# A change to a kernel

A Trainium2 kernel in Tile. Each change is traced through the code before it is run; then its result is given, and at the end why.

## The reference

~~~python
import numpy as np
def setup_inputs():
    batch, channels, d, h, w = (8, 32, 32, 32, 32)
    kernel_size = 2
    return {'x': np.random.randn(batch, channels, d, h, w).astype(np.float32), 'kernel_size': kernel_size}
def reference(x: np.ndarray, kernel_size: int) -> np.ndarray:
    batch, channels, d, h, w = x.shape
    out_d = d // kernel_size
    out_h = h // kernel_size
    out_w = w // kernel_size
    result = np.zeros((batch, channels, out_d, out_h, out_w), dtype=np.float32)
    for i in range(out_d):
        for j in range(out_h):
            for k in range(out_w):
                d_s = i * kernel_size
                h_s = j * kernel_size
                w_s = k * kernel_size
                window = x[:, :, d_s:d_s + kernel_size, h_s:h_s + kernel_size, w_s:w_s + kernel_size].copy()
                result[:, :, i, j, k] = np.mean(window, axis=(-3, -2, -1))
    return result
import numpy as _np_drawn
_drawn = setup_inputs
def setup_inputs():
    _np_drawn.random.seed(59819582)
    return _drawn()
~~~

## The kernel

This version passes the check below.

~~~python
from contextlib import ExitStack
import concourse.bass as bass
import concourse.tile as tile
from concourse import bass_utils, mybir
from concourse._compat import with_exitstack
F32 = mybir.dt.float32
KF = 256
@with_exitstack
def pool_rows(
    ctx: ExitStack,
    tc: tile.TileContext,
    x: bass.AP,
    kernel_size: int,
    out: bass.AP,
):
    nc = tc.nc
    assert kernel_size == 2, "only kernel_size == 2 supported"
    B, C, D, H, W = x.shape
    P = nc.NUM_PARTITIONS
    assert (B * C, D, H, W) == (2 * P, 32, 32, 32)
    add = mybir.AluOpType.add
    xf = x.rearrange("b c d h w -> (b c d h w)")
    of = out.rearrange("b c d h w -> (b c d h w)")
    regions = []
    done = 0
    for pairs in (31, 1):
        n = P * pairs
        regions.append((
            xf[done * 8 * KF:(done + n) * 8 * KF].rearrange("(p f) -> p f", p=P),
            of[done * KF:(done + n) * KF].rearrange("(p f) -> p f", p=P)))
        done += n
    assert done == B * C * D // 2
    pool = ctx.enter_context(tc.tile_pool(name="ring", bufs=1))
    ring = pool.tile([P, 160 * KF], F32, name="ring")
    obuf = pool.tile([P, 32 * KF], F32, name="obuf")
    dummy = pool.tile([P, 1], F32, name="dummy")
    plan = [
        (0, 0, 64, 0),
        (0, 64, 32, 64),
        (0, 96, 32, 96),
        (0, 128, 32, 128),
        (0, 160, 32, 0),
        (0, 192, 32, 32),
        (0, 224, 24, 64),
        (1, 0, 8, 88),
    ]
    stores = [
        (0, 0, 24),
        (0, 24, 7),
        (1, 0, 1),
    ]
    column = [sum((31, 1)[:r]) for r in range(2)]
    def pool_unit(buf, o0, kb):
        od = kb // 8
        a = buf.rearrange("p (o dd e) -> p o dd e", o=od, dd=2)
        b = buf[:, :od * 1024]
        first = nc.vector.tensor_add(
            out=b.rearrange("p (o e) -> p o e", o=od), in0=a[:, :, 0], in1=a[:, :, 1])
        tc.keep_in_program_order(first)
        bv = b.rearrange("p (e ww) -> p e ww", ww=2)
        c = buf[:, od * 1024:od * 1536]
        nc.vector.tensor_add(out=c, in0=bv[:, :, 0], in1=bv[:, :, 1])
        cv = c.rearrange("p (j hh k) -> p j hh k", hh=2, k=16)
        nc.vector.tensor_tensor_reduce(
            out=obuf[:, o0 * KF:(o0 + od) * KF].rearrange("p (j k) -> p j k", k=16),
            in0=cv[:, :, 0], in1=cv[:, :, 1],
            scale=0.125, scalar=0.0, op0=add, op1=add, accum_out=dummy[:, :],
        )
    for r, k0, kb, r0 in plan:
        nc.sync.dma_start(
            out=ring[:, r0 * KF:(r0 + kb) * KF],
            in_=regions[r][0][:, k0 * KF:(k0 + kb) * KF])
        for o in range(0, kb, 32):
            n = min(kb - o, 32)
            pool_unit(ring[:, (r0 + o) * KF:(r0 + o + n) * KF],
                      column[r] + (k0 + o) // 8, n)
    for r, k0, kb in stores:
        c = column[r] + k0
        nc.sync.dma_start(
            out=regions[r][1][:, k0 * KF:(k0 + kb) * KF],
            in_=obuf[:, c * KF:(c + kb) * KF],
        )
def kernel_body(tc: tile.TileContext, x: bass.AP, kernel_size: int, out: bass.AP):
    nc = tc.nc
    pool_rows(tc, x, kernel_size, out)
    tc.close()
    tc.compile()
    blocks = nc.main_func.blocks
    opening, program = blocks[0].instructions, blocks[tc.starting_block_idx].instructions
    load = next(i for i in program if isinstance(i, mybir.InstDMACopy))
    assert load.engine == nc.sync.engine
    barrier = next(
        n for n, i in enumerate(opening)
        if i.engine == load.engine and isinstance(i, mybir.InstDrain))
    program.remove(load)
    opening.insert(barrier, load)
    closing = blocks[-1].instructions
    stores = [
        i for i in program
        if isinstance(i, mybir.InstDMACopy) and "out_" in i.outs[0].memref]
    kept = [u.id for i in stores for u in i.sync_info.on_update]
    final = next(
        i for i in closing
        if i.engine == nc.sync.engine and isinstance(i, mybir.InstDrain))
    waits = {w.id: w for w in final.sync_info.on_wait}
    closing[closing.index(final)] = mybir.InstDrain(
        name=final.name, engine=final.engine, ins=[], outs=[], is_reset_sema=False,
        sync_info=mybir.SyncInfo(
            on_wait=[w for n, w in waits.items() if n not in kept], on_update=[]))
    reset = next(
        n for n, i in enumerate(closing)
        if isinstance(i, mybir.InstDrain) and i.is_reset_sema)
    first, stop = closing[reset].reset_range_start, closing[reset].reset_range_stop
    assert isinstance(closing[reset + 1], mybir.InstISA)
    while len(closing) > reset:
        closing.pop()
    n = first
    while n < stop:
        m = n
        while m < stop and m not in kept:
            m += 1
        if m > n:
            closing.append(mybir.InstDrain(
                name=nc.get_next_instruction_name(), engine=nc.gpsimd.engine, ins=[], outs=[],
                is_reset_sema=True, reset_range_start=n, reset_range_stop=m))
            nc.gpsimd.sem_clear(range(n, m))
        n = m + 1
    for n in kept:
        w = waits[n]
        closing.append(mybir.InstEventSemaphore(
            name=nc.get_next_instruction_name(), engine=nc.sync.engine, ins=[], outs=[],
            sync_info=mybir.SyncInfo(
                on_wait=[w],
                on_update=[mybir.SyncUpdate(
                    sync_type="semaphore", id=n, ant_name=w.ant_name,
                    update_mode="sem-sub-imm", update_value=w.wait_value)])))
_INS = ['x', 'kernel_size']
_OUTS = [((8, 32, 16, 16, 16), 'float32')]
_NUMBERS = {'kernel_size': 2}
def kernel(**inputs):
    import numpy as _np
    import concourse.bacc as _bacc
    import concourse.tile as _tile
    from concourse import mybir as _mybir
    from concourse.bass_utils import run_bass_kernel_spmd as _run
    nc = _bacc.Bacc("TRN2", target_bir_lowering=False, num_devices=1)
    arrays, args = {}, []
    for name in _INS:
        if name in _NUMBERS:
            args.append(_NUMBERS[name])
            continue
        a = _np.ascontiguousarray(inputs[name])
        if a.dtype.kind in "iu":
            a = a.astype(_np.int64)
        arrays[f"in_{name}_dram"] = a
        args.append(nc.dram_tensor(f"in_{name}_dram", a.shape, _mybir.dt.from_np(a.dtype), kind="ExternalInput").ap())
    for i, (shape, dtype) in enumerate(_OUTS):
        dt = _mybir.dt.from_np(_np.dtype(dtype))
        args.append(nc.dram_tensor(f"out_{i}_dram", shape, dt, kind="ExternalOutput").ap())
    with _tile.TileContext(nc) as tc:
        kernel_body(tc, *args)
    r = _run(nc, [arrays], core_ids=[0])
    got = tuple(r.results[0][f"out_{i}_dram"] for i in range(len(_OUTS)))
    return got[0]
~~~

## The check

Each version is built for the chip and then run in the instruction-level simulator with its race detector on. The run must end, and the outputs must be finite and agree with the reference within bounds. A version can fail by a data race, a semaphore race, a deadlock, NaN or inf, wrong values, a read of memory that it has not written, or a refusal by the build. The simulator fills memory that was never written with NaN and refuses most reads of bytes that still belong to an earlier tile. Tile gives a tile its slot at its first write; tiles of one tag take their slots in the order in which the code first writes them, while other ready work may be reordered; a deadlock over slots is found when the kernel is built.

## Change 1, to the kernel above

~~~diff
--- before.py
+++ after.py
@@ -23,7 +23,7 @@
     of = out.rearrange("b c d h w -> (b c d h w)")
     regions = []
     done = 0
-    for pairs in (31, 1):
+    for pairs in (16, 16):
         n = P * pairs
         regions.append((
             xf[done * 8 * KF:(done + n) * 8 * KF].rearrange("(p f) -> p f", p=P),
@@ -35,21 +35,25 @@
     obuf = pool.tile([P, 32 * KF], F32, name="obuf")
     dummy = pool.tile([P, 1], F32, name="dummy")
     plan = [
-        (0, 0, 64, 0),
+        (0, 0, 32, 0),
+        (0, 32, 32, 32),
         (0, 64, 32, 64),
         (0, 96, 32, 96),
-        (0, 128, 32, 128),
-        (0, 160, 32, 0),
-        (0, 192, 32, 32),
-        (0, 224, 24, 64),
-        (1, 0, 8, 88),
+        (1, 0, 32, 128),
+        (1, 32, 32, 0),
+        (1, 64, 16, 32),
+        (1, 80, 16, 48),
+        (1, 96, 16, 64),
+        (1, 112, 8, 80),
+        (1, 120, 8, 88),
     ]
     stores = [
-        (0, 0, 24),
-        (0, 24, 7),
-        (1, 0, 1),
+        (nc.scalar, 0, 0, 16),
+        (nc.sync, 1, 0, 12),
+        (nc.sync, 1, 12, 3),
+        (nc.sync, 1, 15, 1),
     ]
-    column = [sum((31, 1)[:r]) for r in range(2)]
+    column = [sum((16, 16)[:r]) for r in range(2)]
     def pool_unit(buf, o0, kb):
         od = kb // 8
         a = buf.rearrange("p (o dd e) -> p o dd e", o=od, dd=2)
@@ -74,9 +78,9 @@
             n = min(kb - o, 32)
             pool_unit(ring[:, (r0 + o) * KF:(r0 + o + n) * KF],
                       column[r] + (k0 + o) // 8, n)
-    for r, k0, kb in stores:
+    for queue, r, k0, kb in stores:
         c = column[r] + k0
-        nc.sync.dma_start(
+        queue.dma_start(
             out=regions[r][1][:, k0 * KF:(k0 + kb) * KF],
             in_=obuf[:, c * KF:(c + kb) * KF],
         )
~~~

### Trace

1. Hunks in order.
- `for pairs in (16, 16)`: region bounds in `xf` and `of`.
- `plan`: 8 loads become 11, with new ring offsets.
- `stores`: 3 become 4, the first on `nc.scalar`.
- `column`: bases become 0 and 16.
- Store loop: `queue.dma_start`. It touches DMA semaphores and, indirectly, the `kept` rewrite in `kernel_body`.

2. Regions. For pairs=16, n = 128*16 = 2048. Region 0 takes `xf[0:2048*2048]`, region 1 `xf[2048*2048:4096*2048]`, where 8*KF = 2048 elements is one pair of 32x32 planes. After both, done = 4096, and the assert wants 256*32//2 = 4096. Each partition holds 16 pairs, so 128*KF input elements and 16*KF output elements. A pair yields 16*16 = 256 = KF outputs, so input and output splits match.

3. Plan coverage. Region 0: k0 = 0, 32, 64, 96 with kb 32 reaches 128. Region 1: 0-32, 32-64, 64-80, 80-96, 96-112, 112-120, 120-128. Both cover exactly 128 and neither overruns. Output columns by `column[r] + (k0 + o) // 8`: region 0 gives 0, 4, 8, 12; region 1 gives 16, 20, 24, 26, 28, 30, 31, with widths 4, 4, 2, 2, 2, 1, 1. The 32 columns of `obuf` are each written once.

4. Ring slots. Loads L0 to L4 occupy 0-32, 32-64, 64-96, 96-128, 128-160, the whole 160*KF tile and no more. L5 goes to 0-32, L6 to 32-48, L7 to 48-64, L8 to 64-80, L9 to 80-88, L10 to 88-96. Could a reload land before the old data is consumed? L5 overlaps unit 0's accesses, L6 and L7 unit 1's, L8 to L10 unit 2's. They are slices of one tracked tile, so Tile puts waits on the Vector reads and in-place writes. No later loads overlap one another. Footprint is unchanged, so no space sum is due.

5. Unit shapes. kb=32: od=4, `a` is [P,4,2,1024], `b` 4096 elements, `c` is 4096:6144 inside 8192. kb=16: od=2, `b` 2048, `c` 2048:3072 inside 4096. kb=8: od=1, `b` 1024, `c` 1024:1536 inside 2048. For kb=16, `cv` has 1024/32 = 32 j rows of 16, so 512 outputs, equal to 2*KF. For kb=8 it is 16 rows, 256 outputs. Does the in-place first add overwrite unread input? Element (o,e) is written at 1024*o+e, while pending reads sit at 2048*o+e or above, so only a current or consumed element is hit. The Trainium skill's VectorE page gives `tensor_tensor` no two-port mode, so the split-half order does not arise. The second add reads `b` and writes the disjoint `c`. This closes.

6. Stores. (0,0,16) reads columns 0-15; (1,0,12) columns 16-27; (1,12,3) 28-30; (1,15,1) 31. All of `of` is covered once. Writers: columns 0-15 by units 0-3; 16-27 by units 4-7; 28-30 by units 8 and 9; 31 by unit 10. Each has its producer traced earlier. The scalar store reads obuf 0:16*KF while Vector writes from 16*KF on: disjoint bytes. A plain float32 SBUF-to-DRAM copy from ACT is legal; the skill's DMA page names SP and ACT as the HWDGE issuers.

7. Does the rewrite still take the right first load? `load = next(...)` needs the first DMA in the program to be on sync. The scalar store depends on units 0-3, so it cannot precede L0, and L0 has no predecessor to wait for. The assert holds, and the load moves before the barrier with nothing to lose.

8. Are the `kept` ids distinct? A repeated id would be subtracted twice. There are 8 hardware DMA lanes and 15 DMAs. If lanes rotate in scheduled order, L0-L7 take 0-7, L8-L10 take 0-2, and the stores 3, 4, 5, 6. Could the scalar store be scheduled ahead of some loads and shift lanes into a clash? The last loads need only unit 2, while the store needs unit 3, and it is traced later. Even one position earlier, at index 10, it would take lane 2, with the other three at 4, 5, 6. A clash needs index 4, 5 or 6, which would precede L5 or L6, both ready well before unit 3. The ids stay distinct under rotation. The exact lane assignment is not in the printed code.

9. Reuse of lanes. Lane 0: L0 then L8; Vector consumes L0 in unit 0, and L8 waits for unit 2. Lane 1: L1 then L9, which follows unit 2. Lane 2: L2 then L10, which follows unit 2, so L2's increments are complete. Sync may itself wait on L0, L1, L2 for the overwrites by L5, L6, L8; those waits precede L8, L9 and L10 on the same sequencer. Lane 3: L3 then the scalar store, gated by unit 3. Lane 4: L4 then the store gated by unit 7. Lanes 5 and 6: L5 and L6 then the stores gated by units 9 and 10. No wait of 16 can be filled by a mix of two transfers.

10. The tail. Lanes 3-6 reach 32. The final sync drain must name each unobserved lane, else `waits[n]` raises a KeyError. No wait of sync on a store is printed before the tail, the scalar one included, so all four ids should be there with value 32. The new drain leaves them out, and Pool clears only the ranges around them: the loop skips each member of `kept`. Sync then waits for each and subtracts 32. For the scalar store, is the subtraction ordered after all increments? Its wait for the full 32 includes both L3's and the store's 16. Is Vector's earlier wait on L3 ordered before the subtraction? Vector passes it before joining the closing barrier, which precedes the events.

11. Does Pool clear the Vector semaphore that ACT waits on before ACT has passed the wait? ACT issues the store only after that wait, in its own stream ahead of its share of the closing barrier; Pool's clear comes after the barrier. The store's data may still fly, but its lane is excluded from the clear and sync waits for it. Deadlock: for their data, sync stores wait on Vector, Vector waits on loads and on its own earlier adds, and loads precede all sync stores in trace order, so these data waits form no cycle.

12. Weighing. Geometry, slots, hazards and values close by count. The riskiest new access is the ACT-queue store of obuf columns 0-15, whose completion is left out of the drain; `on_wait=[w]` followed by `sem-sub-imm` of `w.wait_value` closes it. What remains is the unseen lane assignment and tail waits once a second queue is in use. The forecast is a pass.

Verdict before the run: it passes the check (chance of passing: 84 in 100).

### Result

The version deadlocked.

~~~text
DeadlockException: Deadlock detected!
simulate(): machine quiescent with 1 timeline(s) still parked — deadlock:
  Core 0: SP is stuck at I-149 (EventSemaphore): DMAHW5_49 (Sem106) is 0 and must be >= 32. Everything found on this core that adds to it has run; SP I-107 (DMACopy, kernel.py:83) is the last in program order.
~~~

## Trying a fix

SP waits at I-149 for `DMAHW5_49` to reach 32, but it is 0 though every adder, ending with the line 83 store I-107, has run. Pool skips ids in `kept`, so only an earlier `sem-sub-imm` of 32 can have emptied it: 106 stands twice in `kept`. At 16 per DMA, 32 means two stores and no load. Under rotation over eight lanes these are positions 5 and 13. Only the new `(nc.scalar, 0, 0, 16)` can be a store at 5, likely scheduled before L5; then (1, 12, 3) is 13. Step 8 excluded that order. A repair must settle each semaphore once. Dropping repeats in `kept` feeds the single subtracting loop, keeps the scalar queue and depends on no particular lane assignment.

~~~diff
--- before.py
+++ after.py
@@ -103,5 +103,5 @@
         i for i in program
         if isinstance(i, mybir.InstDMACopy) and "out_" in i.outs[0].memref]
-    kept = [u.id for i in stores for u in i.sync_info.on_update]
+    kept = list(dict.fromkeys(u.id for i in stores for u in i.sync_info.on_update))
     final = next(
         i for i in closing
~~~

Each stored-to lane now gets one event. For `DMAHW5_49` it waits for 32, which counts both stores in full whichever finishes first, and subtracts 32 once, leaving 0. Pool's ranges and the drain's filter only test membership, so they stay as they were. Space and data flow do not change. The remaining risk is a semaphore race hidden by the deadlock, from two queues sharing one lane; no partial count is read by the tail, so a pass is likely. Chance of passing: 88 in 100.

The patched version passed the check.

The pass confirms that one wait and one subtraction per semaphore settle the tail. It does not show the scheduled order: the sixth place of the `nc.scalar` store rests on an assumed lane rotation. The patch cures the fault, adds no order and gives up no part of the change. Deduplicating in `for n in kept:` would serve as well. The patched version was not run on a chip.

## Why change 1 failed

The deciding rule comes from the code: `for n in kept:` appends one event per entry, and a value subtracted once cannot meet the same wait again. The kernel before the change was protected by its three stores, all on sync after eight loads, which evidently received distinct ids. Nothing in the printed lines asserted that. A chip executing these events would hang too (not run).

The trace in hindsight. Step 8 went wrong. It asked the right question, "Are the `kept` ids distinct?", and even named index 5 as a clash, then closed it with "both ready well before unit 3". Readiness was taken for scheduled position, although the new store is on another queue and other ready work may be reordered. The printed code neither deduplicated `kept` nor asserted distinct ids, so distinctness rested on an order nobody had shown.

Step 9's pairing of lane 5 with L5 and one store is also false: a total of 32 with a repeated id leaves no room for a load. Step 10 repeats that picture of one store per lane and checks only one subtraction per semaphore. Its statement that sync "waits for each and subtracts 32" should have been run for a repeated id. Step 11's deadlock check looks only for a cycle among the data waits and leaves out the events of the tail, where the hang was. Step 12 then cites that very pair of lines as what closes the risk.

To carry over. Where a kernel rewrites its final semaphore waits per DMA, a change to the number, order or queue of its DMAs can put two of them on one semaphore. Check that each wait can still be met after the subtractions before it; do not infer distinct ids from trace order.
